# A change to a kernel

A Trainium2 kernel in Tile. Each change is traced through the code before it is run; then its result is given, and at the end why.

## The reference

~~~python
import jax, jax.numpy as jnp
from jax import lax
import numpy as np
D_MODEL = 2048
BATCH = 1
SEQ = 512
DEPTH = 1
CHUNK = 64
PLE_DIM = 256
EPS = 1e-6
ATT_HEAD_DIM = 64
ATT_WIDTH = D_MODEL // 2
ATT_HEADS = ATT_WIDTH // ATT_HEAD_DIM
BAND_CHUNKS = 9
MAX_REL_DIST = 256
GLA_HEADS = 4
GLA_WIDTH = D_MODEL // 2
GLA_DV = GLA_WIDTH // GLA_HEADS
GLA_KEY_WIDTH = GLA_WIDTH // 2
GLA_DK = GLA_KEY_WIDTH // GLA_HEADS
GLA_GATE_RANK = 16
GLA_GATE_TAU = 16.0
MIX_WIDTH = ATT_WIDTH + GLA_WIDTH
IN_SPLITS = (ATT_WIDTH, ATT_WIDTH, ATT_WIDTH,
             GLA_KEY_WIDTH, GLA_KEY_WIDTH,
             GLA_WIDTH, GLA_WIDTH,
             GLA_GATE_RANK)
IN_PROJ_WIDTH = sum(IN_SPLITS)
D_FF = 5632
CONV_WIDTH = 3
kernel_name = "hybrid_chunked_attn_gla_convffn_ple"
def rms_norm(x, w):
    xf = x.astype(jnp.float32)
    y = xf * lax.rsqrt(jnp.mean(xf * xf, axis=-1, keepdims=True) + EPS)
    return (y * w.astype(jnp.float32)).astype(x.dtype)
def split_cols(t, sizes):
    idx = [int(v) for v in np.cumsum(sizes)[:-1]]
    return jnp.split(t, idx, axis=-1)
def rel_pos_bias(table):
    q_idx = jnp.arange(CHUNK) + (BAND_CHUNKS - 1) * CHUNK
    k_idx = jnp.arange(BAND_CHUNKS * CHUNK)
    dist = jnp.clip(q_idx[:, None] - k_idx[None, :], -MAX_REL_DIST, MAX_REL_DIST) + MAX_REL_DIST
    return table[:, dist]
def chunked_band_attention(q, k, v, bias_table):
    B, T, H, hd = q.shape
    nc = T // CHUNK
    pad = (BAND_CHUNKS - 1) * CHUNK
    band = BAND_CHUNKS * CHUNK
    k_pad = jnp.pad(k, ((0, 0), (pad, 0), (0, 0), (0, 0)))
    v_pad = jnp.pad(v, ((0, 0), (pad, 0), (0, 0), (0, 0)))
    bias = rel_pos_bias(bias_table).astype(jnp.float32)[None]
    key_off = jnp.arange(band) - pad
    q_chunks = q.reshape(B, nc, CHUNK, H, hd).transpose(1, 0, 2, 3, 4)
    scale = hd ** -0.5
    neg = jnp.finfo(jnp.float32).min
    def one_chunk(args):
        c, qc = args
        start = c * CHUNK
        kb = lax.dynamic_slice_in_dim(k_pad, start, band, axis=1)
        vb = lax.dynamic_slice_in_dim(v_pad, start, band, axis=1)
        s = jnp.einsum('bqhd,bkhd->bhqk', qc, kb).astype(jnp.float32) * scale + bias
        valid = (start + key_off) >= 0
        s = jnp.where(valid[None, None, None, :], s, neg)
        pr = jax.nn.softmax(s, axis=-1).astype(vb.dtype)
        return jnp.einsum('bhqk,bkhd->bqhd', pr, vb)
    out = lax.map(one_chunk, (jnp.arange(nc), q_chunks))
    return out.transpose(1, 0, 2, 3, 4).reshape(B, T, H * hd)
def gated_linear_attention(q, k, v, log_a):
    B, T, H, dk = q.shape
    dv = v.shape[-1]
    nc = T // CHUNK
    def to_chunks(t):
        return t.reshape(B, nc, CHUNK, H, t.shape[-1]).transpose(0, 1, 3, 2, 4).astype(jnp.float32)
    qc = to_chunks(q) * (dk ** -0.5)
    kc = to_chunks(k)
    vc = to_chunks(v)
    b = jnp.cumsum(to_chunks(log_a), axis=3)
    b_last = b[:, :, :, -1:, :]
    q_dec = qc * jnp.exp(b)
    k_inv = kc * jnp.exp(-b)
    k_to_end = kc * jnp.exp(b_last - b)
    causal = jnp.tril(jnp.ones((CHUNK, CHUNK), dtype=bool))
    attn = jnp.where(causal, jnp.einsum('bnhid,bnhjd->bnhij', q_dec, k_inv), 0.0)
    o_intra = jnp.einsum('bnhij,bnhjv->bnhiv', attn, vc)
    chunk_update = jnp.einsum('bnhjd,bnhjv->bnhdv', k_to_end, vc)
    chunk_decay = jnp.exp(b_last[:, :, :, 0, :])
    def step(S, xs):
        upd, dec = xs
        return dec[..., None] * S + upd, S
    S0 = jnp.zeros((B, H, dk, dv), jnp.float32)
    _, S_prev = lax.scan(step, S0, (chunk_update.transpose(1, 0, 2, 3, 4),
                                    chunk_decay.transpose(1, 0, 2, 3)))
    S_prev = S_prev.transpose(1, 0, 2, 3, 4)
    o_inter = jnp.einsum('bnhid,bnhdv->bnhiv', q_dec, S_prev)
    o = o_intra + o_inter
    return o.transpose(0, 1, 3, 2, 4).reshape(B, T, H, dv)
def causal_depthwise_conv(u, w, bias):
    T = u.shape[1]
    up = jnp.pad(u, ((0, 0), (CONV_WIDTH - 1, 0), (0, 0)))
    y = bias
    for tap in range(CONV_WIDTH):
        y = y + up[:, tap:tap + T] * w[tap]
    return y
def setup_inputs(seed: int = 0) -> dict:
    key = jax.random.key(seed)
    ks = jax.random.split(key, 20)
    f32 = jnp.float32
    def nrm(k, shape, scale):
        return jax.random.normal(k, shape, f32) * scale
    def gain(k, shape):
        return 1.0 + 0.05 * jax.random.normal(k, shape, f32)
    return {
        "x": nrm(ks[0], (BATCH, SEQ, D_MODEL), 1.0),
        "p": nrm(ks[1], (DEPTH, BATCH, SEQ, PLE_DIM), 1.0),
        "norm_mix_w": gain(ks[2], (DEPTH, D_MODEL)),
        "w_in": nrm(ks[3], (DEPTH, D_MODEL, IN_PROJ_WIDTH), D_MODEL ** -0.5),
        "att_rel_bias": nrm(ks[4], (DEPTH, ATT_HEADS, 2 * MAX_REL_DIST + 1), 0.3),
        "w_gla_gate_up": nrm(ks[5], (DEPTH, GLA_GATE_RANK, GLA_KEY_WIDTH), GLA_GATE_RANK ** -0.5),
        "b_gla_gate": nrm(ks[6], (DEPTH, GLA_KEY_WIDTH), 0.5),
        "gla_norm_w": gain(ks[7], (DEPTH, GLA_DV)),
        "w_out": nrm(ks[8], (DEPTH, MIX_WIDTH, D_MODEL), MIX_WIDTH ** -0.5),
        "norm_ffn_w": gain(ks[9], (DEPTH, D_MODEL)),
        "w_ffn_up": nrm(ks[10], (DEPTH, D_MODEL, 2 * D_FF), D_MODEL ** -0.5),
        "w_ffn_conv": nrm(ks[11], (DEPTH, CONV_WIDTH, 2 * D_FF), CONV_WIDTH ** -0.5),
        "b_ffn_conv": nrm(ks[12], (DEPTH, 2 * D_FF), 0.02),
        "w_ffn_down": nrm(ks[13], (DEPTH, D_FF, D_MODEL), D_FF ** -0.5),
        "norm_ple_w": gain(ks[14], (DEPTH, D_MODEL)),
        "w_ple_gate": nrm(ks[15], (DEPTH, D_MODEL, D_MODEL), D_MODEL ** -0.5),
        "w_ple_proj": nrm(ks[16], (DEPTH, PLE_DIM, D_MODEL), PLE_DIM ** -0.5),
        "final_norm_w": gain(ks[17], (D_MODEL,)),
    }
def reference(x, p, norm_mix_w, w_in, att_rel_bias, w_gla_gate_up, b_gla_gate, gla_norm_w,
              w_out, norm_ffn_w, w_ffn_up, w_ffn_conv, b_ffn_conv, w_ffn_down,
              norm_ple_w, w_ple_gate, w_ple_proj, final_norm_w):
    B, T, _ = x.shape
    for i in range(DEPTH):
        h = rms_norm(x, norm_mix_w[i])
        proj = h @ w_in[i]
        q_a, k_a, v_a, q_g, k_g, v_g, r_g, gate_lr = split_cols(proj, IN_SPLITS)
        hs_a = (B, T, ATT_HEADS, ATT_HEAD_DIM)
        y_a = chunked_band_attention(q_a.reshape(hs_a), k_a.reshape(hs_a), v_a.reshape(hs_a),
                                     att_rel_bias[i])
        gate_logit = (gate_lr @ w_gla_gate_up[i] + b_gla_gate[i]).astype(jnp.float32)
        log_a = (jax.nn.log_sigmoid(gate_logit) / GLA_GATE_TAU).reshape(B, T, GLA_HEADS, GLA_DK)
        o_g = gated_linear_attention(q_g.reshape(B, T, GLA_HEADS, GLA_DK),
                                     k_g.reshape(B, T, GLA_HEADS, GLA_DK),
                                     v_g.reshape(B, T, GLA_HEADS, GLA_DV), log_a)
        o_g = rms_norm(o_g.astype(x.dtype), gla_norm_w[i]).reshape(B, T, GLA_WIDTH)
        y_g = o_g * jax.nn.silu(r_g)
        x = x + jnp.concatenate([y_a, y_g], axis=-1) @ w_out[i]
        h = rms_norm(x, norm_ffn_w[i])
        u = causal_depthwise_conv(h @ w_ffn_up[i], w_ffn_conv[i], b_ffn_conv[i])
        u_gate, u_val = jnp.split(u, 2, axis=-1)
        x = x + (jax.nn.gelu(u_gate) * u_val) @ w_ffn_down[i]
        h = rms_norm(x, norm_ple_w[i])
        g = jax.nn.sigmoid(h @ w_ple_gate[i])
        x = x + g * (p[i] @ w_ple_proj[i])
    return rms_norm(x, final_norm_w)
_drawn_inputs = setup_inputs
def setup_inputs(seed=0):
    import zlib
    import numpy as np
    out = dict(_drawn_inputs(seed))
    spreads = {}
    factors = {'gla_norm_w': 2.707, 'b_ffn_conv': 4.21, 'norm_ple_w': 21.289, 'att_rel_bias': 3.219}
    for name, (base, spread) in spreads.items():
        noise = np.random.default_rng([zlib.crc32(name.encode()), seed]).standard_normal(out[name].shape)
        drawn = base * np.exp(spread * noise) if base else spread * noise
        out[name] = __import__('jax').numpy.asarray(drawn.astype(out[name].dtype))
    for name, factor in factors.items():
        out[name] = (out[name] * factor).astype(out[name].dtype)
    return out
~~~

## The kernel

This version passes the check below. Parts that the changes do not touch are left out, as marked.

~~~python
from contextlib import ExitStack
import concourse.bass as bass
import concourse.tile as tile
from concourse import mybir
from concourse.masks import make_identity
from concourse._compat import with_exitstack
F32 = mybir.dt.float32
F32R = mybir.dt.float32r
I32 = mybir.dt.int32
AF = mybir.ActivationFunctionType
ALU = mybir.AluOpType
P = 128
T = 512
D = 2048
KD = D // P
CHUNK = 64
NCH = T // CHUNK
TT = T // P
# ... lines 19 to 38 stand in the diff
    nc.gpsimd.memset(ones, 1.0)
    epst = cp.tile([P, 1], F32, name="epst")
    nc.gpsimd.memset(epst, EPS)
    warm = cp.tile([P, 1], F32, name="warm")
    nc.scalar.activation(warm, ones[:, 0:1], AF.Copy)
    pw = pa.tile([P, T], F32, tag="aux", name="pw")
    for _ in range(11):
        nc.tensor.matmul(pw[:, :P], ones, ones, start=True, stop=True)
# ... lines 47 to 62 stand in the diff
                between()
            c = slice(i * w, (i + 1) * w)
            nc.sync.dma_start(raw[:, c], src[:, c])
            nc.scalar.activation(hi[:, c], raw[:, c], AF.Copy)
            nc.vector.tensor_tensor(lo[:, c], raw[:, c], hi[:, c].bitcast(F32), ALU.subtract)
        return hi, lo
    def mm3(po, whi, wlo, act, start, stop):
        nc.tensor.matmul(po, whi, act[:, 0, :], start=start, stop=False)
        nc.tensor.matmul(po, whi, act[:, 1, :], start=False, stop=False)
        nc.tensor.matmul(po, wlo, act[:, 0, :], start=False, stop=stop)
    def proj(po, srcs, acts, name, order=None):
        nk = len(acts)
        order = list(order or range(nk))
        per = 8
        tiles = {}
        for i, kt in enumerate(order):
            h = kt // per
            if h not in tiles:
                tiles[h] = srcs[h] if isinstance(srcs[h], tuple) else wtile(srcs[h], f"{name}_{h}")
            hi, lo = tiles[h]
            o = (kt % per) * P
            mm3(po, hi[:, o:o + P], lo[:, o:o + P], acts[kt], i == 0, i == nk - 1)
    def split(dst, src):
        nc.scalar.activation(dst[:, 0, :], src, AF.Copy)
        nc.vector.tensor_tensor(dst[:, 1, :], src, dst[:, 0, :].bitcast(F32), ALU.subtract)
    def split_scaled(dst, src, col):
        nc.scalar.activation(dst[:, 0, :], src, AF.Copy, scale=col)
        nc.vector.scalar_tensor_tensor(dst[:, 1, :], src, col, dst[:, 0, :].bitcast(F32), ALU.mult, ALU.subtract)
    def sq_acc(src, first, cl=slice(0, T)):
        if first:
            nc.scalar.activation(acc[:, cl], src, AF.Square)
        else:
            s = tp.tile([P, T], F32, tag="sq", name="sq")[:, cl]
            nc.scalar.activation(s, src, AF.Square)
            nc.vector.tensor_tensor(acc[:, cl], acc[:, cl], s, ALU.add)
# ... lines 98 to 112 left out
    def rstd_bc(rt):
        nt = rt.shape[1]
        dg = tp.tile([P, T], F32, tag="dg", name="dg", bufs=1)
        for t in range(nt):
            nc.vector.tensor_scalar(dg[:, t * P:(t + 1) * P], ident, rt[:, t:t + 1], None, ALU.mult)
        pb = psum_aux("pb")[:, :nt * P]
        nc.tensor.matmul(pb, ones, dg[:, :nt * P], start=True, stop=True)
        return pb
    def rstd_wide(sumsq, n, dst):
        c = sumsq.shape[1]
        ms = psum_aux("msw")[:, :c]
        nc.tensor.matmul(ms, ones, sumsq, start=True, stop=True)
        nc.scalar.activation(dst, ms, AF.Ln, scale=1.0 / n, bias=epst)
        a = tp.tile([P, T], F32, tag="nwa", name="nwa", bufs=1)[:, :c]
        t = tp.tile([P, T], F32, tag="dg", name="nwt", bufs=1)[:, :c]
        nc.vector.tensor_scalar(a, ms, 1.0 / n, EPS, ALU.mult, ALU.add)
        nc.scalar.activation(dst, dst, AF.Exp, scale=-0.5)
        nc.vector.tensor_tensor(t, dst, dst, ALU.mult)
        nc.vector.scalar_tensor_tensor(t, t, -0.5, a, ALU.mult, ALU.mult)
# ... lines 132 to 139 stand in the diff
    gnw = cols[:, 4 * KD + 4:4 * KD + 6]
    h1 = []
    def load_input(kt):
        if kt == 0:
            nc.sync.dma_start(cols, A["cols"])
        xt = xslot(kt, f"x0_{kt}")
        nc.sync.dma_start(xt, A["x"][kt])
        h = slot(kt, f"h1_{kt}")
        split_scaled(h, xt, nmix[:, kt:kt + 1])
        h1.append(h)
        return xt
    def vproj(src, V, start=False):
        for c in range(2):
            ps = [psum_mm(f"v{c}_{t}") for t in range(TT)]
            for kp in range(KD // 2):
                first = start and c == 0
                xs = []
                if first and kp > 0:
                    xs.append(load_input(2 * kp))
                hi, lo = wtile(src[c, kp], f"wv{c}_{kp}", 2 if first and kp < 2 else 1,
# ... lines 160 to 166 left out
                for j in range(2):
                    kt = 2 * kp + j
                    wh = hi[:, j * T:(j + 1) * T]
                    wl = lo[:, j * T:(j + 1) * T]
# ... lines 171 to 177 left out
    def first_stats():
        rstd_tok([acc], D, rtok)
        nc.scalar.activation(rb, rstd_bc(rtok), AF.Copy)
    onorm = []
    def gate_block(j):
        pr = psum_mm("pr")
        proj(pr, [A["w_blk"][24 + j, i] for i in range(2)], h1, f"wr{j}")
        r = tp.tile([P, T], F32, tag="sq", name="r")
        nc.vector.tensor_tensor(r, pr, rb, ALU.mult)
# ... lines 187 to 195 stand in the diff
            causal = gp.tile([P, P], I32, name="causal")
            nc.gpsimd.memset(causal, 1)
            nc.gpsimd.affine_select(causal, causal, pattern=[[1, P]], compare_op=ALU.is_ge, fill=0, base=0, channel_multiplier=-1)
            attn_t = []
            for i in range(2):
                t = gp.tile([P, T], F32, name=f"attnT{i}")
                nc.gpsimd.memset(t, 0.0)
                attn_t.append(t)
            V = vp.tile([P, TT, 1024], F32, tag="V", name="Vg")
# ... lines 205 to 213 stand in the diff
            nc.scalar.activation(g3[:, :, 0:16], gl3, AF.Copy)
            nc.vector.tensor_tensor(g3[:, :, 16:32], gl3, g3[:, :, 0:16].bitcast(F32), ALU.subtract)
            plr = psum_mm("plr")
            for kt in range(KD):
                w = glh[:, kt * 32:kt * 32 + P]
                nc.tensor.matmul(plr, w, h1[kt][:, 0, :], start=kt == 0, stop=False)
                nc.tensor.matmul(plr, w, h1[kt][:, 1, :], start=False, stop=kt == KD - 1)
            lr = gp.tile([P, T], F32, name="lr")[0:32]
            nc.vector.tensor_tensor(lr, plr[0:32, :], rb[0:32, :], ALU.mult)
            def gt(name, tag, bufs=1, cols=T):
                return gp.tile([P, cols], F32, tag=tag, name=name, bufs=bufs)
            def gla_proj(hd):
# ... lines 226 to 238 left out
                last = cs3[:, :, CHUNK - 1:CHUNK]
# ... lines 240 to 270 left out
            def gla_core(hd, eb, en, dd, dec2):
# ... lines 272 to 290 left out
                at = attn_t[hd % 2]
# ... lines 292 to 295 left out
                for t in range(TT - 1):
                    pu = psum_aux("pu")[:, 0:256]
# ... lines 298 to 306 left out
                for vb in range(2):
                    po = psum_aux("po")
                    for t in range(TT):
                        sl = slice(t * P, (t + 1) * P)
                        c0 = hd * 256 + vb * P
# ... lines 312 to 319 left out
                        s3 = tp.tile([P, T], F32, tag="sq", name="s3")
# ... lines 321 to 328 left out
            st = gla_proj(0)
            for hd in range(1, 4):
                nxt = gla_proj(hd)
                gla_core(hd - 1, *st)
                st = nxt
            gate_block(0)
            gate_block(1)
            gla_core(3, *st)
# ... lines 337 to 343 stand in the diff
                qf = ap.tile([P, T], F32, tag="qkf", name="qf")
                nc.vector.scalar_tensor_tensor(qf, pq, 0.125, rb, ALU.mult, ALU.mult)
                Q = [ap.tile([P, T], F32R, tag=f"Q{s}", name=f"Q{s}") for s in range(2)]
                for s in range(2):
                    a, z = s * 64, 64 - s * 64
                    nc.scalar.activation(Q[s][a:a + 64], qf[a:a + 64], AF.Copy)
                    nc.vector.tensor_tensor(Q[s][z:z + 64], qf[a:a + 64], Q[s][a:a + 64].bitcast(F32), ALU.subtract)
# ... lines 351 to 388 left out
            def att_transpose(probs):
                PT = []
                for s in range(2):
                    pt = ap.tile([P, TT, T], F32, tag=f"PT{s}", name=f"PT{s}")
# ... lines 393 to 402 left out
            def att_out(b, PT):
                py = psum_aux("py")
                for kt in range(TT):
                    for s in range(2):
                        c0 = (2 * b + s) * 64
# ... lines 408 to 414 left out
            for b in range(9):
# ... lines 416 to 419 left out
                if b > 0:
                    PT = att_transpose(probs)
                if b < 8:
                    Kh, Kl = att_k(b)
                else:
                    gate_block(3)
                if b > 0:
# ... lines 427 to 583 stand in the diff
    return np.ascontiguousarray(w.reshape(k // 1024, 8, P, m // P, P).transpose(3, 0, 2, 1, 4).reshape(m // P, k // 1024, P, 1024))
def _vblocks(w):
    import numpy as np
    return np.ascontiguousarray(w.reshape(KD // 2, 2, P, 2, T).transpose(3, 0, 2, 1, 4).reshape(2, KD // 2, P, 1024))
def _layout(x, p, norm_mix_w, w_in, att_rel_bias, w_gla_gate_up, b_gla_gate, gla_norm_w,
            w_out, norm_ffn_w, w_ffn_up, w_ffn_conv, b_ffn_conv, w_ffn_down,
            norm_ple_w, w_ple_gate, w_ple_proj, final_norm_w):
# ... lines 591 to 594 left out
    a = {
# ... lines 596 to 602 left out
        "w_v_g": _vblocks(wi[:, 4096:5120]),
        "w_gate": c(wi[:, 6144:6160].reshape(KD, P, 16).transpose(1, 0, 2).reshape(P, KD * 16)),
        "w_out": _blocks(w_out[0]),
        "w_up": _blocks(w_ffn_up[0]),
        "conv": c(np.concatenate([w_ffn_conv[0], b_ffn_conv[0][None]], axis=0).reshape(4, 2 * FB, P).transpose(2, 1, 0)),
        "w_ple_gate": _blocks(w_ple_gate[0]),
# ... lines 609 to 618 stand in the diff
def kernel(**inputs):
    import numpy as np
    import concourse.bacc as bacc
    from concourse.bass_utils import run_bass_kernel_spmd
    arrays = _layout(**{k: np.asarray(v) for k, v in inputs.items()})
    nc = bacc.Bacc("TRN2", target_bir_lowering=False, num_devices=1)
    A = {}
    for n, a in arrays.items():
        A[n] = nc.dram_tensor("in_" + n, a.shape, mybir.dt.from_np(a.dtype), kind="ExternalInput").ap()
# ... lines 628 to 633 left out
~~~

## The check

Each version is built for the chip and then run in the instruction-level simulator with its race detector on. The run must end, and the outputs must be finite and agree with the reference within bounds. A version can fail by a data race, a semaphore race, a deadlock, NaN or inf, wrong values, a read of memory that it has not written, or a refusal by the build. The simulator fills memory that was never written with NaN and refuses most reads of bytes that still belong to an earlier tile. Tile gives a tile its slot at its first write; tiles of one tag take their slots in the order in which the code first writes them, while other ready work may be reordered; a deadlock over slots is found when the kernel is built.

## Change 1, to the kernel above

~~~diff
--- before.py
+++ after.py
@@ -19,20 +19,33 @@
 EPS = 1e-6
 DFF = 5632
 FB = DFF // P
-GROUPS = (4, 8, 8, 8, 8, 8)
+CHUNKS = (16, 14, 14)
 TAU = 16.0
 NEG = -1.0e30
+OPS = ("R11", "R21", "R22", "N1", "T3", "N2", "T4")
+PRODUCTS = {"P1": ("L11", "R11", "A"), "P2": ("L12", "R21", "B"), "P6": ("S2", "N2", "A"), "P5": ("S1", "N1", "C"),
+            "P7": ("S3", "T3", "A"), "P3": ("S4", "R22", "C"), "P4": ("L22", "T4", "A")}
+PLAIN = ("P1", "P2", "P6", "P5", "P7", "P3", "P4")
+LATE_B = ("P1", "P3", "P6", "P5", "P7", "P2", "P4")
+HALVES = ("P1", "P2", "P6", "P7", "P4", "P5", "P3")
+RINGS = {"wr": ("r0", "r1", "r2"), "wh": ("h0", "h1", "h2"), "wl": ("l0", "l1", "l2"), "u": ("u0", "u1"),
+         "c": ("c0", "c1"), "x": ("x0", "x1")}
+PAIR_TAGS = ("r3", "r4", "r5", "r6", "r7", "u0", "u1", "c0")
+LATE = ("c1", "x0", "x1")
+RAW = ("L11", "L12", "S1", "S2", "S3", "S4", "L22")
 @with_exitstack
 def encoder_block(ctx: ExitStack, tc: tile.TileContext, A, out):
     nc = tc.nc
     PSUM = bass.MemoryType.PSUM
     cp = ctx.enter_context(tc.tile_pool(name="const", bufs=1))
-    hp = ctx.enter_context(tc.tile_pool(name="h", bufs=1))
-    xp = ctx.enter_context(tc.tile_pool(name="x", bufs=1))
-    wp = ctx.enter_context(tc.tile_pool(name="w", bufs=3))
     tp = ctx.enter_context(tc.tile_pool(name="tmp", bufs=2))
-    pm = ctx.enter_context(tc.tile_pool(name="pm", bufs=4, space=PSUM))
-    pa = ctx.enter_context(tc.tile_pool(name="pa", bufs=4, space=PSUM))
+    pg = ctx.enter_context(tc.tile_pool(name="pages", bufs=1))
+    dp = ctx.enter_context(tc.tile_pool(name="dram", bufs=1, space=bass.MemoryType.DRAM))
+    hctx = ExitStack()
+    hp = hctx.enter_context(tc.tile_pool(name="h", bufs=1))
+    pctx = ExitStack()
+    pm = pctx.enter_context(tc.tile_pool(name="pm", bufs=4, space=PSUM))
+    pa = pctx.enter_context(tc.tile_pool(name="pa", bufs=4, space=PSUM))
     ident = cp.tile([P, P], F32, name="ident")
     make_identity(nc, ident)
     ones = cp.tile([P, P], F32, name="ones")
@@ -47,16 +60,26 @@
     acc = cp.tile([P, T], F32, name="acc")
     rb = cp.tile([P, T], F32, name="rb")
     rtok = cp.tile([P, TT], F32, name="rtok")
+    cw = cp.tile([P, 2 * FB, 4], F32, name="cw")
+    counts = {}
+    def page(ring, name, dt=F32, shape=(P, 1024)):
+        tags = RINGS[ring]
+        i = counts.get(ring, 0)
+        counts[ring] = i + 1
+        tag = tags[i % len(tags)]
+        return page_pool(tag).tile(list(shape), dt, tag=tag, name=name)
+    late = []
+    def page_pool(tag):
+        return late[0] if tag in LATE else pg
+    aux = [lambda name: pa.tile([P, T], F32, tag="aux", name=name)]
     def psum_mm(name):
         return pm.tile([P, T], F32, tag="mm", name=name)
     def psum_aux(name):
-        return pa.tile([P, T], F32, tag="aux", name=name)
-    def wtile(src, name, parts=1, between=None, dst=None):
+        return aux[0](name)
+    def wtile(src, name, parts=1, between=None):
         n = src.shape[1]
-        raw = wp.tile([P, 1024], F32, tag="wr", name=name + "_r")
-        if dst is None:
-            dst = [wp.tile([P, 1024], F32R, tag=t, name=name + t) for t in ("wh", "wl")]
-        hi, lo = dst
+        raw = page("wr", name + "_r")
+        hi, lo = page("wh", name + "_h", F32R), page("wl", name + "_l", F32R)
         w = n // parts
         for i in range(parts):
             if i and between is not None:
@@ -132,8 +155,9 @@
         nc.vector.scalar_tensor_tensor(dst, t, 1.5, dst, ALU.add, ALU.mult)
     def slot(i, name, dt=F32R):
         return hp.tile([P, 2, T], dt, tag=f"h{i}", name=name)
+    pairs = [pg.tile([P, 2, T], F32, tag=t, name=f"pair_{t}") for t in PAIR_TAGS]
     def xslot(i, name):
-        return xp.tile([P, T], F32, tag=f"x{i}", name=name)
+        return pairs[i % 8][:, i // 8, :]
     cols = cp.tile([P, 4 * KD + 6], F32, name="cols")
     nmix, nffn, nple, nfin = (cols[:, i * KD:(i + 1) * KD] for i in range(4))
     bgate = cols[:, 4 * KD:4 * KD + 4]
@@ -187,9 +211,9 @@
         nc.scalar.activation(r, r, AF.Silu)
         nc.vector.tensor_tensor(onorm[j], onorm[j], r, ALU.mult)
     with ExitStack() as mix:
-        vp = mix.enter_context(tc.tile_pool(name="v", bufs=1))
+        vp = mix.enter_context(tc.tile_pool(name="v", bufs=1, side="right"))
         with ExitStack() as gctx:
-            gp = gctx.enter_context(tc.tile_pool(name="gla", bufs=1))
+            gp = gctx.enter_context(tc.tile_pool(name="gla", bufs=1, side="right"))
             reset = gp.tile([P, T], F32, name="reset")
             nc.gpsimd.memset(reset, 1.0)
             nc.gpsimd.memset(reset.rearrange("p (c j) -> p c j", j=CHUNK)[:, :, 0:1], 0.0)
@@ -205,9 +229,9 @@
             vproj(A["w_v_g"], V, True)
             up2 = gp.tile([P, T], F32, name="up2")[0:32]
             nc.sync.dma_start(up2, A["gate_up"])
-            gl = wp.tile([P, 1024], F32, tag="wr", name="wgate_r")
+            gl = page("wr", "wgate_r")
             nc.sync.dma_start(gl[:, :256], A["w_gate"])
-            glh = wp.tile([P, 1024], F32R, tag="wh", name="glh")
+            glh = page("wh", "glh", F32R)
             nc.scalar.activation(glh[:, KD * 32:KD * 32 + 96], attn_t[0][:, 0:96], AF.Copy)
             gl3 = gl[:, :256].rearrange("p (k r) -> p k r", r=16)
             g3 = glh[:, :KD * 32].rearrange("p (k r) -> p k r", r=32)
@@ -337,7 +361,7 @@
         Va = vp.tile([P, TT, 1024], F32, tag="V", name="Va")
         ya = []
         with ExitStack() as actx:
-            ap = actx.enter_context(tc.tile_pool(name="att", bufs=1))
+            ap = actx.enter_context(tc.tile_pool(name="att", bufs=1, side="right"))
             def att_q(b):
                 pq = psum_mm("pqa")
                 proj(pq, [A["w_blk"][b, i] for i in range(2)], h1, f"wqa{b}")
@@ -427,157 +451,397 @@
                     att_out(b - 1, PT)
                 if b < 8:
                     probs = att_probs(b, Q, Kh, Kl)
-    fp = ctx.enter_context(tc.tile_pool(name="ffn", bufs=1))
-    def gslot(j, name, dt=F32R):
-        return fp.tile([P, 2, T], dt, tag=f"g{j}", name=name)
-    ymix = []
-    for b in range(8):
-        g = gslot(b, f"ya_s{b}")
-        split(g, ya[b])
-        ymix.append(g)
+    late.append(ctx.enter_context(tc.tile_pool(name="late", bufs=1, side="right", reuse_waits="tile")))
+    xa = ctx.enter_context(tc.tile_pool(name="xa", bufs=1, side="right", reuse_waits="tile"))
+    def scratch(name, shape):
+        return dp.tile(list(shape), F32, name=name)
+    def operand_scratch(name, kb):
+        n = (min(4, kb), kb - 4)
+        return {(op, g): dp.tile([P, n[g] * 256], F32, name=f"{name}_{op}{g}") for op in OPS for g in range(2)}
+    def store_operand(xd, op, k, src):
+        c = k % 4 * 256
+        nc.sync.dma_start(xd[op, k // 4][:, c:c + 256], src)
+    def store_pair(xd, k, a, b, parts=None):
+        t = page("x", "tp").rearrange("p (o t) -> p o t", o=4)
+        a0, a1, b0, b1 = a[:, 0:256], a[:, 256:512], b[:, 0:256], b[:, 256:512]
+        store_operand(xd, "R11", k, a0)
+        store_operand(xd, "R21", k, b0)
+        store_operand(xd, "R22", k, b1)
+        nc.vector.tensor_tensor(t[:, 0, :], a0, a1, ALU.subtract)
+        store_operand(xd, "N1", k, t[:, 0, :])
+        nc.vector.tensor_tensor(t[:, 1, :], b1, a1, ALU.subtract)
+        store_operand(xd, "T3", k, t[:, 1, :])
+        nc.vector.scalar_tensor_tensor(t[:, 2, :], t[:, 0, :], -1.0, b1, ALU.mult, ALU.subtract)
+        store_operand(xd, "N2", k, t[:, 2, :])
+        nc.vector.scalar_tensor_tensor(t[:, 3, :], t[:, 2, :], -1.0, b0, ALU.mult, ALU.subtract)
+        store_operand(xd, "T4", k, t[:, 3, :])
+    mixd = operand_scratch("mix", 8)
+    def mix_pair(b):
+        store_pair(mixd, b, pairs[b][:, 0, :], pairs[b][:, 1, :])
+    for b in range(4):
+        mix_pair(b)
     for j in range(4, 8):
         gate_block(j)
-    for j in range(8):
-        h = slot(j, f"yg_s{j}")
-        split(h, onorm[j])
-        ymix.append(h)
-    xr = []
-    for kt in range(KD):
-        t = xslot(kt, f"x1_{kt}")
-        nc.sync.dma_start(t, A["x"][kt])
-        xr.append(t)
-    h2 = []
-    for m in range(KD):
-        po = psum_mm("pout")
-        order = None if m < KD - 1 else list(range(8, 16)) + list(range(8))
-        proj(po, [A["w_out"][m, i] for i in range(2)], ymix, f"wo{m}", order)
-        nc.vector.tensor_tensor(xr[m], po, xr[m], ALU.add)
-        h = slot((m + 8) % KD, f"h2_{m}")
-        split_scaled(h, xr[m], nffn[:, m:m + 1])
-        sq_acc(xr[m], m == 0)
-        h2.append(h)
-    cw = fp.tile([P, 2 * FB, 4], F32, name="cw")
+        mix_pair(j)
+    hctx.close()
+    xb = ctx.enter_context(tc.tile_pool(name="xb", bufs=1, reuse_waits="tile"))
+    X_TAGS = [(op, g) for op in ("R11", "R21", "N2", "N1", "T3", "R22", "T4") for g in range(2)]
+    def xtile(op, g, name, dt=F32R):
+        pool = xa if X_TAGS.index((op, g)) < 6 else xb
+        return pool.tile([P, 2, 1024], dt, tag=f"{op}{g}", name=name)
     nc.sync.dma_start(cw, A["conv"])
-    upad = []
-    for s in range(2):
-        for i in range(2):
-            u = fp.tile([P, T + 2], F32, name=f"u{s}{i}")
-            nc.vector.memset(u[:, 0:2], 0.0)
-            upad.append(u)
-    h3 = [None] * KD
-    f0 = 0
-    for gi, ng in enumerate(GROUPS):
-        g = []
-        for j in range(ng):
-            f = f0 + j
-            conv = []
+    pt = xtile("R22", 1, "pT", F32)[:, 0, :].rearrange("p (k t) -> p k t", k=2)
+    nc.sync.dma_start(pt, A["p"].rearrange("k p t -> p k t"))
+    ps_ = xtile("T4", 1, "ps").rearrange("p h (k t) -> p k h t", k=2)
+    for k in range(2):
+        split(ps_[:, k], pt[:, k, :])
+    ppd = scratch("ppd", (8, 2, P, T))
+    for m4 in range(4):
+        hi, lo = wtile(A["w_ple_proj"][m4], f"wpp{m4}")
+        for i in range(0, 4, 2):
+            o = xtile(("R22", "T4")[i // 2], 0, "pp", F32)[:, 0, :].rearrange("p (s t) -> p s t", s=2)
             for s in range(2):
-                blk = s * FB + f
-                pu = psum_mm("pup")
-                proj(pu, [A["w_up"][blk, i] for i in range(2)], h2, f"wu{blk}")
-                if f == 0 and s == 0:
-                    rstd_wide(acc, D, rb)
-                u = upad[2 * s + f % 2]
-                nc.vector.tensor_tensor(u[:, 2:], pu, rb, ALU.mult)
-                c = fp.tile([P, T], F32, tag=f"c{s}", name=f"c{s}", bufs=2)
-                nc.scalar.activation(c, u[:, 2:], AF.Identity, scale=cw[:, blk, 2:3], bias=cw[:, blk, 3:4])
-                nc.vector.scalar_tensor_tensor(c, u[:, 1:T + 1], cw[:, blk, 1:2], c, ALU.mult, ALU.add)
-                nc.vector.scalar_tensor_tensor(c, u[:, 0:T], cw[:, blk, 0:1], c, ALU.mult, ALU.add)
-                conv.append(c)
-            nc.scalar.activation(conv[0], conv[0], AF.Gelu_apprx_tanh)
-            nc.vector.tensor_tensor(conv[1], conv[0], conv[1], ALU.mult)
-            gs = gslot(j, f"g{gi}_{j}")
-            split(gs, conv[1])
-            g.append(gs)
-        last = gi == len(GROUPS) - 1
-        for m in range(KD):
-            po = psum_mm("pdn")
-            proj(po, [A[f"w_dn{gi}"][m]], g, f"wd{gi}_{m}")
-            nc.vector.tensor_tensor(xr[m], po, xr[m], ALU.add)
-            if last:
-                h = slot(m, f"h3_{m}")
-                split_scaled(h, xr[m], nple[:, m:m + 1])
-                sq_acc(xr[m], m == 0)
-                h3[m] = h
-        f0 += ng
-    ps_ = []
-    for k in range(2):
-        t = fp.tile([P, T], F32, tag="r", name="pT", bufs=2)
-        nc.sync.dma_start(t, A["p"][k])
-        s = gslot(k, f"pT{k}")
-        split(s, t)
-        ps_.append(s)
-    def ple_mm(m, cl, proj_w, gate_w):
-        n = cl.stop - cl.start
-        pp = psum_aux("pp")[:, :n]
-        for k in range(2):
-            c0 = ((m % 4) * 2 + k) * P
-            mm3(pp, proj_w[0][:, c0:c0 + P], proj_w[1][:, c0:c0 + P], ps_[k][:, :, cl], k == 0, k == 1)
-        pg = psum_mm("pg")[:, :n]
-        proj(pg, gate_w, [h[:, :, cl] for h in h3], f"wpg{m}")
-        return pp, pg
-    def ple_add(m, cl, pp, pg):
-        n = cl.stop - cl.start
-        s = fp.tile([P, T], F32, tag="c0", name="sg", bufs=2)[:, :n]
-        nc.vector.tensor_tensor(s, pg, rb[:, cl], ALU.mult)
-        nc.scalar.activation(s, s, AF.Sigmoid)
-        nc.vector.tensor_tensor(s, pp, s, ALU.mult)
-        nc.vector.tensor_tensor(xr[m][:, cl], xr[m][:, cl], s, ALU.add)
-    def gate_src(m):
-        return [A["w_ple_gate"][m, i] for i in range(2)]
-    full = slice(0, T)
-    lo_half, hi_half = slice(0, T // 2), slice(T // 2, T)
-    for m in range(KD - 2):
-        if m % 4 == 0:
-            dst = None
-            if m == KD - 4:
-                dst = [gslot(6 + i, f"wpp_{i}").rearrange("p a t -> p (a t)") for i in range(2)]
-            pw_ = wtile(A["w_ple_proj"][m // 4], f"wpp{m}", dst=dst)
-        pp, pg = ple_mm(m, full, pw_, gate_src(m))
-        if m == 0:
+                m = 4 * m4 + i + s
+                pp = psum_mm("pp")
+                for k in range(2):
+                    c0 = ((i + s) * 2 + k) * P
+                    mm3(pp, hi[:, c0:c0 + P], lo[:, c0:c0 + P], ps_[:, k], k == 0, k == 1)
+                nc.scalar.activation(o[:, s, :], pp, AF.Copy)
+                nc.sync.dma_start(ppd[m % 8, m // 8], o[:, s, :])
+    pctx.close()
+    pp_ = ctx.enter_context(tc.tile_pool(name="banks", bufs=1, space=PSUM, reuse_waits="tile"))
+    nbank = [0]
+    def aux_bank(name):
+        nbank[0] += 1
+        return pp_.tile([P, T], F32, tag=f"b{6 + nbank[0] % 2}", name=name)
+    aux[0] = aux_bank
+    class Stage:
+        def __init__(self, name, units, kb, xd, weights, after, first=PLAIN, last=PLAIN, begin=None):
+            self.name, self.kb, self.xd, self.weights, self.after = name, kb, xd, weights, after
+            self.begin = begin or (lambda u: None)
+            self.n = (4, kb - 4)
+            self.x = {}
+            self.units = [Unit(self, u, first if i == 0 else last if i == len(units) - 1 else PLAIN)
+                          for i, u in enumerate(units)]
+            self.units[-1].last = True
+            self.units[0].first = True
+        def prepare(self, op, g):
+            w = self.n[g] * 256
+            t = xtile(op, g, f"{self.name}_{op}{g}")
+            self.x[op, g] = t
+            raw = t[:, 1, :w]
+            nc.sync.dma_start(raw.bitcast(F32), self.xd[op, g])
+            nc.scalar.activation(t[:, 0, :w], raw.bitcast(F32), AF.Copy)
+            nc.vector.tensor_tensor(raw, raw.bitcast(F32), t[:, 0, :w].bitcast(F32), ALU.subtract)
+    class Unit:
+        def __init__(self, stage, u, order):
+            self.stage, self.u, self.order = stage, u, order
+            self.first = self.last = False
+            self.w = {}
+            self.uses = dict(L11=2, L12=2, S1=2, S2=2, S3=1, S4=1, L22=1)
+            self.seen = set()
+            self.banks = {}
+    def base(unit):
+        return 7 * unit.index
+    def raw_page(unit, name):
+        s = base(unit) + RAW.index(name)
+        t = pg.tile([P, 1024], F32, tag=f"r{s % 8}", name=name.lower())
+        unit.w[name] = t
+        return t
+    def load(s):
+        i, j = divmod(s, 7)
+        if i >= len(units):
+            return
+        unit, name = units[i], RAW[j]
+        n = unit.stage.kb * P
+        src = lambda q: unit.stage.weights(unit.u, q)
+        if name in ("L11", "L12", "L22"):
+            nc.sync.dma_start(raw_page(unit, name)[:, :n], src(name))
+        elif name in ("S1", "S3"):
+            t = raw_page(unit, name)[:, :n]
+            nc.sync.dma_start(t, src("L21"))
+            nc.gpsimd.dma_start(t, src("L22" if name == "S1" else "L11"), accum_op=ALU.add)
+    def used(unit, name):
+        unit.uses[name] -= 1
+        if unit.uses[name] == 0:
+            load(base(unit) + RAW.index(name) + 8)
+    def ensure(unit, name):
+        if name not in ("S2", "S4") or name in unit.w:
+            return
+        p, q = {"S2": ("S1", "L11"), "S4": ("S2", "L12")}[name]
+        ensure(unit, p)
+        n = unit.stage.kb * P
+        t = raw_page(unit, name)
+        nc.vector.tensor_tensor(t[:, :n], unit.w[p][:, :n], unit.w[q][:, :n], ALU.add)
+        used(unit, p)
+        used(unit, q)
+    def prep(i):
+        if i >= len(steps):
+            return
+        unit, prod = steps[i]
+        name = PRODUCTS[prod][0]
+        n = unit.stage.kb * P
+        ensure(unit, name)
+        raw = unit.w[name]
+        hi, lo = page("wh", "wh", F32R), page("wl", "wl", F32R)
+        nc.scalar.activation(hi[:, :n], raw[:, :n], AF.Copy)
+        nc.vector.tensor_tensor(lo[:, :n], raw[:, :n], hi[:, :n].bitcast(F32), ALU.subtract)
+        unit.w[prod] = hi, lo
+        used(unit, name)
+        if i + 1 < len(steps):
+            nxt, np_ = steps[i + 1]
+            ensure(nxt, PRODUCTS[np_][0])
+    def bank(unit, name):
+        if name not in unit.banks:
+            if name == "D":
+                unit.banks[name] = aux_bank("accD")
+            else:
+                tag = "ABC".index(name) + 3 * (unit.index % 2)
+                unit.banks[name] = pp_.tile([P, T], F32, tag=f"b{tag}", name="acc" + name)
+            return unit.banks[name], True
+        return unit.banks[name], False
+    def product(unit, prod):
+        _, op, b = PRODUCTS[prod]
+        if prod == "P3" and "P5" not in unit.seen:
+            b = "D"
+        unit.seen.add(prod)
+        t, fresh = bank(unit, b)
+        t = t[:, 0:256]
+        hi, lo = unit.w[prod]
+        st = unit.stage
+        kb = st.kb
+        for k in range(kb):
+            x = st.x[op, k // 4]
+            c = slice(k % 4 * 256, k % 4 * 256 + 256)
+            w = slice(k * P, k * P + P)
+            end = k == kb - 1
+            kw = {} if fresh else {"skip_group_check": True}
+            nc.tensor.matmul(t, hi[:, w], x[:, 0, c], start=fresh and k == 0, stop=False, **kw)
+            nc.tensor.matmul(t, hi[:, w], x[:, 1, c], start=False, stop=False, **kw)
+            nc.tensor.matmul(t, lo[:, w], x[:, 0, c], start=False, stop=end, **kw)
+        if not hasattr(unit, "o"):
+            unit.o = page("u", "u").rearrange("p (s t) -> p s t", s=2)
+            unit.have = set()
+        q = {"P1": [("C11", 1)], "P2": [("C11", 1)], "P6": [("C12", 1)], "P5": [("C22", -1)],
+             "P7": [("C22", -1)], "P3": [("C12", 1)], "P4": [("C21", -1)]}[prod]
+        if prod == "P5" and "P3" in unit.seen:
+            q = q + [("C12", 1)]
+        for quarter, sign in q:
+            s, h = int(quarter[1]) - 1, int(quarter[2]) - 1
+            dst = unit.o[:, s, 256 * h:256 * h + 256]
+            if quarter not in unit.have:
+                unit.have.add(quarter)
+                nc.scalar.activation(dst, t, AF.Copy, scale=float(sign))
+            else:
+                nc.vector.tensor_tensor(dst, dst, t, ALU.add if sign > 0 else ALU.subtract)
+    x_in = A["x"].rearrange("(s m) p t -> m p s t", s=2)
+    streams = [x_in] + [scratch(f"x{i}d", (8, P, 2, T)) for i in range(1, 4)]
+    h2d, h3d = operand_scratch("h2", 8), operand_scratch("h3", 8)
+    gd = [operand_scratch(f"g{i}", n // 2) for i, n in enumerate(CHUNKS)]
+    x3d = scratch("x3d", (8, P, 2, T))
+    def load_x(src, unit):
+        unit.xs = page("c", "xs").rearrange("p (s t) -> p s t", s=2)
+        nc.sync.dma_start(unit.xs, src[unit.u])
+    def squares(t, first):
+        for s in range(2):
+            sq_acc(t[:, s, :], first and s == 0)
+    def residual(dst, unit):
+        nc.vector.tensor_tensor(unit.xs, unit.o, unit.xs, ALU.add)
+        nc.sync.dma_start(dst[unit.u], unit.xs)
+    def normed(xd, col, unit):
+        m = unit.u
+        for s in range(2):
+            nc.scalar.activation(unit.o[:, s, :], unit.xs[:, s, :], AF.Copy, scale=col[:, m + 8 * s:m + 8 * s + 1])
+        store_pair(xd, m, unit.o[:, 0, :], unit.o[:, 1, :])
+    def residual_quarters(dst, xd, col, unit):
+        m = unit.u
+        t = page("x", "tp").rearrange("p (o t) -> p o t", o=4)
+        for s, h, op in ((0, 0, "R11"), (1, 1, "R22"), (0, 1, None), (1, 0, "R21")):
+            c = slice(256 * h, 256 * h + 256)
+            nc.vector.tensor_tensor(unit.xs[:, s, c], unit.o[:, s, c], unit.xs[:, s, c], ALU.add)
+            nc.scalar.activation(unit.o[:, s, c], unit.xs[:, s, c], AF.Copy, scale=col[:, m + 8 * s:m + 8 * s + 1])
+            if op:
+                store_operand(xd, op, m, unit.o[:, s, c])
+            a0, a1, b0, b1 = (unit.o[:, i // 2, 256 * (i % 2):256 * (i % 2) + 256] for i in range(4))
+            if (s, h) == (0, 1):
+                nc.vector.tensor_tensor(t[:, 0, :], a0, a1, ALU.subtract)
+                store_operand(xd, "N1", m, t[:, 0, :])
+                nc.vector.scalar_tensor_tensor(t[:, 2, :], t[:, 0, :], -1.0, b1, ALU.mult, ALU.subtract)
+                store_operand(xd, "N2", m, t[:, 2, :])
+                nc.vector.tensor_tensor(t[:, 1, :], b1, a1, ALU.subtract)
+                store_operand(xd, "T3", m, t[:, 1, :])
+            if (s, h) == (1, 0):
+                nc.vector.scalar_tensor_tensor(t[:, 3, :], t[:, 2, :], -1.0, b0, ALU.mult, ALU.subtract)
+                store_operand(xd, "T4", m, t[:, 3, :])
+        nc.sync.dma_start(dst[m], unit.xs)
+    def after_norm(src_dst, xd, col):
+        def after(unit):
+            first = unit.first
+            if unit.last:
+                return [lambda: residual_quarters(src_dst, xd, col, unit), lambda: squares(unit.xs, first)], True
+            return [None, lambda: residual(src_dst, unit), lambda: squares(unit.xs, first),
+                    lambda: normed(xd, col, unit)], False
+        return after
+    def after_add(dst):
+        def after(unit):
+            return [None, lambda: residual(dst, unit)], False
+        return after
+    rb2 = rb[:, None, :].broadcast_to([P, 2, T])
+    held = {}
+    def after_up(unit):
+        f, c = unit.u, None
+        tasks = []
+        def scale():
+            if unit.first:
+                rstd_wide(acc, D, rb)
+            nc.vector.tensor_tensor(unit.o, unit.o, rb2, ALU.mult)
+            unit.c = page("c", "cv").rearrange("p (s t) -> p s t", s=2)
+        def tap(s, j):
+            blk = s * FB + f
+            u, c = unit.o[:, s, :], unit.c[:, s, :]
+            if j == 2:
+                nc.scalar.activation(c, u, AF.Identity, scale=cw[:, blk, 2:3], bias=cw[:, blk, 3:4])
+            else:
+                d = 2 - j
+                nc.vector.scalar_tensor_tensor(c[:, d:], u[:, :T - d], cw[:, blk, j:j + 1], c[:, d:], ALU.mult, ALU.add)
+        def gate():
+            nc.scalar.activation(unit.c[:, 0, :], unit.c[:, 0, :], AF.Gelu_apprx_tanh)
+            g = unit.c[:, 1, :]
+            nc.vector.tensor_tensor(g, unit.c[:, 0, :], g, ALU.mult)
+            ci, k, second = unit.slot
+            if not second:
+                held[0] = g
+            else:
+                store_pair(gd[ci], k, held[0], g)
+        tasks.append(scale)
+        for s in range(2):
+            tasks.append(lambda s=s: [tap(s, 2), tap(s, 1), tap(s, 0)])
+        tasks.append(gate)
+        return tasks, False
+    def begin_gate(unit):
+        load_x(streams[3], unit)
+        unit.pp = page("x", "ppl").rearrange("p (s t) -> p s t", s=2)
+        nc.sync.dma_start(unit.pp, ppd[unit.u].rearrange("s p t -> p s t"))
+    def gated(unit, c=slice(0, T)):
+        o, w = unit.o[:, :, c], c.stop - c.start
+        if unit.first:
             rstd_wide(acc, D, rb)
-        ple_add(m, full, pp, pg)
-        sq_acc(xr[m], m == 0)
-    kept = []
-    for m in (KD - 2, KD - 1):
-        tiles = []
-        for i in range(2):
-            dst = None
-            if m == KD - 2:
-                dst = [gslot(2 + 2 * i + j, f"wpg_{i}{j}").rearrange("p a t -> p (a t)") for j in range(2)]
-            tiles.append(wtile(A["w_ple_gate"][m, i], f"wpg{m}_{i}", dst=dst))
-        kept.append(tiles)
-        ple_add(m, lo_half, *ple_mm(m, lo_half, pw_, tiles))
-        sq_acc(xr[m][:, lo_half], False, lo_half)
-    def rms_tokens(parts, name):
+        nc.vector.tensor_tensor(o, o, rb[:, None, c].broadcast_to([P, 2, w]), ALU.mult)
+        nc.scalar.activation(o, o, AF.Sigmoid)
+        nc.vector.tensor_tensor(o, o, unit.pp[:, :, c], ALU.mult)
+        nc.vector.tensor_tensor(unit.xs[:, :, c], unit.xs[:, :, c], o, ALU.add)
+        for s in range(2):
+            sq_acc(unit.xs[:, s, c], unit.first and s == 0, c)
+    def after_gate(unit):
+        def finished():
+            gated(unit)
+            nc.sync.dma_start(x3d[unit.u], unit.xs)
+        return [None, finished], False
+    blk2 = lambda w: lambda m, q: w[m + 8 * (q[1] == "2"), int(q[2]) - 1]
+    stages = [Stage("wo", list(range(8)), 8, mixd, blk2(A["w_out"]), after_norm(streams[1], h2d, nffn),
+                    begin=lambda u: load_x(streams[0], u))]
+    order, f0, slots = [], 0, {}
+    for ci, n in enumerate(CHUNKS):
+        for k in range(n // 2):
+            for second in range(2):
+                f = f0 + k + second * n // 2
+                order.append(f)
+                slots[f] = (ci, k, second)
+        f0 += n
+    stages.append(Stage("up", order, 8, h2d, lambda f, q: A["w_up"][f + FB * (q[1] == "2"), int(q[2]) - 1], after_up,
+                        first=LATE_B))
+    for u in stages[1].units:
+        u.slot = slots[u.u]
+    mids = streams[1:3] + [scratch("x2d_", (8, P, 2, T)), streams[3]]
+    for ci, n in enumerate(CHUNKS):
+        stages.append(Stage(f"dn{ci}", list(range(8)), n // 2, gd[ci], blk2(A[f"w_dn{ci}"]),
+                            after_add(mids[ci + 1]) if ci < 2 else after_norm(streams[3], h3d, nple),
+                            begin=lambda u, s=mids[ci]: load_x(s, u)))
+    stages.append(Stage("pg", list(range(8)), 8, h3d, blk2(A["w_ple_gate"]), after_gate, first=LATE_B, last=HALVES,
+                        begin=begin_gate))
+    units = [u for st in stages for u in st.units]
+    steps = []
+    for i, u in enumerate(units):
+        u.index = i
+        steps += [(u, p) for p in u.order]
+    for s in range(8):
+        load(s)
+    for op in [PRODUCTS[p][1] for p in stages[0].units[0].order]:
+        for g in range(2):
+            stages[0].prepare(op, g)
+    prep(0)
+    prep(1)
+    pending = []
+    x3 = {}
+    def rms_tokens(parts):
         rt = tp.tile([P, TT], F32, tag="rt", name="rt")[:, :2]
         rstd_tok(parts, D, rt)
-        pb = rstd_bc(rt)
-        rf = fp.tile([P, T], F32, tag="r", name=name, bufs=2)[:, :T // 2]
-        nc.scalar.activation(rf, pb, AF.Copy)
-        return pb, rf
-    def finish(cl, pb, rf, slots):
-        for m4 in range(4):
-            o = slots(m4)
-            for i in range(4):
-                m = 4 * m4 + i
-                if i == 3:
-                    nc.gpsimd.tensor_scalar(xr[m][:, cl], xr[m][:, cl], nfin[:, m:m + 1], None, ALU.mult)
-                    nc.gpsimd.tensor_tensor(o[:, i, :], xr[m][:, cl], rf, ALU.mult)
-                else:
-                    nc.vector.scalar_tensor_tensor(o[:, i, :], xr[m][:, cl], nfin[:, m:m + 1], pb, ALU.mult, ALU.mult)
-                if i % 2 == 1:
-                    nc.sync.dma_start(out[m - 1:m + 1, :, cl].rearrange("m p t -> p m t"), o[:, i - 1:i + 1, :])
-    pb0, rf0 = rms_tokens([acc[:, lo_half]], "rf0")
-    ple_add(KD - 2, hi_half, *ple_mm(KD - 2, hi_half, pw_, kept[0]))
-    sq_acc(xr[KD - 2][:, hi_half], False, hi_half)
-    ple_add(KD - 1, hi_half, *ple_mm(KD - 1, hi_half, pw_, kept[1]))
-    sq = tp.tile([P, T], F32, tag="sq", name="sq")[:, hi_half]
-    nc.scalar.activation(sq, xr[KD - 1][:, hi_half], AF.Square)
-    pb1, rf1 = rms_tokens([acc[:, hi_half], sq], "rf1")
-    finish(lo_half, rf0, rf0,
-           lambda m4: wp.tile([P, 1024], F32, tag="wr", name=f"out{m4}").rearrange("p (b t) -> p b t", t=T // 2))
-    finish(hi_half, pb1, rf1, lambda m4: gslot(2 + m4, f"fin{m4}", F32).rearrange("p a (b t) -> p (a b) t", t=T // 2))
+        return rstd_bc(rt)
+    def reload(i):
+        t = xtile(("R11", "R21")[i // 2], i % 2, "x3", F32)
+        for j in range(2):
+            m = 2 * i + j
+            if m < 7:
+                x3[m] = t[:, j, :].rearrange("p (s t) -> p s t", s=2)
+                nc.sync.dma_start(x3[m], x3d[m])
+    out2 = out.rearrange("(s m) p t -> m p s t", s=2)
+    def finish(c, pb):
+        for m in range(8):
+            t = x3[m]
+            for s in range(2):
+                b = m + 8 * s
+                nc.vector.scalar_tensor_tensor(t[:, s, c], t[:, s, c], nfin[:, b:b + 1], pb, ALU.mult, ALU.mult)
+            nc.sync.dma_start(out2[m][:, :, c], t[:, :, c])
+    for i, (unit, prod) in enumerate(steps):
+        j = i % 7
+        st = unit.stage
+        if j == 0 and not unit.first:
+            st.begin(unit)
+        prep(i + 2)
+        final = unit is units[-1]
+        si = stages.index(st)
+        if (unit.last or unit.first) and si + unit.last < len(stages):
+            nxt = stages[si + 1] if unit.last else st
+            if (unit.last and si + 1 < len(stages)) or (unit.first and si > 0):
+                at = j if unit.last else 7 + j
+                done = {PRODUCTS[p][1]: n for n, p in enumerate(stages[stages.index(nxt) - 1].units[-1].order)}
+                for n, p in enumerate(nxt.units[0].order):
+                    op = PRODUCTS[p][1]
+                    for g in range(2):
+                        when = max(done[op] + 1, 2 * n + 1 if n < 3 else n + 4)
+                        if when == at and (op, g) not in nxt.x:
+                            nxt.prepare(op, g)
+        product(unit, prod)
+        if pending:
+            left = 7 - j
+            for _ in range(-(-len(pending) // left)):
+                task = pending.pop(0)
+                if task:
+                    task()
+        if j == 6 and unit.first:
+            st.begin(unit)
+        if final and prod in ("P1", "P2"):
+            for n in range(2):
+                reload(2 * (prod == "P2") + n)
+        if final and prod == "P4":
+            lo_half = slice(0, 256)
+            gated(unit, lo_half)
+            x3[unit.u] = unit.xs
+            pb0 = rms_tokens([acc[:, lo_half]])
+        if j == 6 and not final:
+            tasks, now = st.after(unit)
+            assert not pending
+            if now:
+                for t in tasks:
+                    if t:
+                        t()
+            else:
+                pending = list(tasks)
+    hi_half = slice(256, T)
+    gated(unit, hi_half)
+    pb1 = rms_tokens([acc[:, hi_half]])
+    finish(lo_half, pb0)
+    finish(hi_half, pb1)
 def _blocks(w):
     import numpy as np
     k, m = w.shape
@@ -609,10 +873,10 @@
         "w_ple_proj": c(w_ple_proj[0].reshape(2, P, 4, 4, P).transpose(2, 1, 3, 0, 4).reshape(4, P, 1024)),
     }
     f0 = 0
-    for gi, ng in enumerate(GROUPS):
-        wd = w_ffn_down[0][f0 * P:(f0 + ng) * P]
-        a[f"w_dn{gi}"] = c(wd.reshape(ng, P, KD, P).transpose(2, 1, 0, 3).reshape(KD, P, ng * P))
-        f0 += ng
+    for ci, n in enumerate(CHUNKS):
+        wd = w_ffn_down[0][f0 * P:(f0 + n) * P]
+        a[f"w_dn{ci}"] = c(wd.reshape(2, n // 2, P, KD, P).transpose(3, 0, 2, 1, 4).reshape(KD, 2, P, n // 2 * P))
+        f0 += n
     pos = np.arange(P)[:, None] + (T - P) - np.arange(T)[None, :]
     a["bias"] = c(att_rel_bias[0][:, np.clip(pos, -256, 256) + 256])
     return a
~~~

### Trace

1. The diff, in order.
- Constants: `GROUPS` becomes `CHUNKS = (16, 14, 14)`; tables for seven-product block multiplication and for the page rings.
- Pools: `xp`, `wp`, `fp` go; `pg` (pages), DRAM pool `dp`, and closable `hctx`, `pctx` come.
- `page()` deals tags round robin; `wtile` uses it; `cw` moves to `const`.
- `xslot` returns half of a `pairs` tile; `v`, `gla`, `att` pools move to `side="right"`.
- The tail (w_out, FFN, PLE, final norm) is replaced by `Stage`/`Unit` code with DRAM scratch for operands and residuals, PSUM tags b0 to b7, and a step loop.
- `_layout` stores `w_dn{ci}` by half blocks.

2. Is the algebra right? `S1`=L21+L22, `S2`=S1+L11, `S3`=L21+L11, `S4`=S2+L12. `store_pair` gives N1=a0-a1, T3=b1-a1, N2=-N1-b1, T4=-N2-b0. With the first block row of weights negated, these are the Winograd sums. C11=P1+P2, C12=P1+P6+P5+P3, C22=-(P1+P6+P7+P5), C21=-(P1+P6+P7+P4). Under `PLAIN`, bank A holds P1, then P1+P6, then P1+P6+P7, then all four, and bank C holds P5, then P5+P3; each `q` list fits. `LATE_B` puts P3 into bank D and adds P5 to C12 separately. `HALVES` does P4 fifth, so C11 and C21 (the low token half) are complete for `gated(unit, lo_half)`. The algebra holds.

3. Do the PSUM bits hold? One group lives in each bank: A, B, C at b0 to b5 by unit parity, D at b6 or b7. `start=fresh and k == 0` clears once; later products use `start=False`, so bits set by the first product make them add. The Trainium skill's PSUM page allows a synchronised read in mid group. DVE adds take one PSUM input. No fault here.

4. Space with late and xa open and hp still open. `const`: 512+512+32+32+2048+2048+32+1408+288 = 6912 bytes. `tmp`: sq 4096, dg 2048, nwa 2048, rt 64, plus small tags in omitted lines, about 8300. `pages`: r0-r7, h0-h2, l0-l2, u0, u1, c0 = 17 × 4096 = 69632. `h`: 65536. `late`: 12288. `xa`: 6 × 8192 = 49152. The sum is about 211820 against about 212,800. It fits by about 1 KiB on visible lines; the `tmp` tags in lines 98 to 112 are not shown.

5. Rings. `prep(i + 2)` precedes `product(i)`, so three wh/wl pairs are live, as many as the ring has. Raw slot s%8: `used` calls `load(s + 8)` when the last use is issued. For S2 of unit i, s-8 is S1 of unit i-1, consumed by earlier preps. For S4 it is S3 of unit i-1. L11 of unit i follows L22 of unit i-2. The use counts (L11 2, L12 2, S1 2, S2 2, S3 1, S4 1, L22 1) agree with PRODUCTS plus `ensure`. No slot cycle here. Ring `c`: up holds two `cv` pages until `store_pair`, then the next; closed by `store_pair(gd[ci], k, held[0], g)` preceding the third page.

6. The name `"x3d"`: `scratch(f"x{i}d"...)` for i in 1..3 creates x1d, x2d, x3d, and later `x3d = scratch("x3d", ...)` repeats the name without a tag in a pool of one buffer. Would they share a slot? If they did, the first write of the second would wait for unit 7's load from `streams[3]`, which stands later in code behind the `c` ring, a cycle. The passing code only shows that differently named untagged tiles (`attnT0`, `attnT1`) stay apart; it has no visible repeat. This stays possible, not certain.

7. The operand reloads between stages. What does `prepare` read, and when is it written? `prepare` issues `nc.sync.dma_start(raw.bitcast(F32), self.xd[op, g])` over the full width `self.n[g] * 256`. For `up`, `xd` is `h2d`; g=1 holds blocks k=4..7, 1024 columns.
The writers of `h2d` are `normed` for wo units 0 to 6 and `residual_quarters` for unit 7.

8. Times for wo to up. In wo's last unit, `unit.last` is true, si=0, `nxt` is up, `at = j`. `done` comes from PLAIN: R11:0, R21:1, N2:2, N1:3, T3:4, R22:5, T4:6. For up's first unit (`LATE_B`), n=0 is P1 with op R11: `when = max(0 + 1, 2*0 + 1)` = 1. At j=1 the loop `for g in range(2)` calls `prepare("R11", 0)` and `prepare("R11", 1)`.

9. What stands in `h2d["R11",1]` at that point? k=4 and k=5 were stored in earlier units. Unit 6 left four pending tasks `[None, residual, squares, normed]`; one is popped per step after `product`, at j=0,1,2,3, so `normed` of k=6 is issued at j=3. Unit 7's operand is stored by `residual_quarters` only after `if j == 6 and not final`. Both come after the j=1 read in program order.

10. Could a dependency repair this? Tile orders a read after writes already traced. A write traced afterwards becomes the later access in a write-after-read pair. So columns 512:1024 of `h2d["R11",1]` are read before any instruction writes them. No earlier initialisation of this DRAM tile exists: `operand_scratch` only calls `dp.tile`. Does a later prepare refresh them? `(op, g) not in nxt.x` stops a second one. So the R11 operand for k=6 and k=7 comes from unwritten memory.

11. The other ops in that boundary: R22 has when=max(6,3)=6, read at j=6 before `residual_quarters`, so k=7 is missing there too. N2, n=2: max(3,5)=5, again missing k=7. The same pattern recurs at dn2 to pg with `h3d`. The up to dn0 boundary and dn0 to dn1, dn1 to dn2 are safe at first sight, as `gd` chunks are mostly complete; the last pair of `gd[2]` is stored long before dn2.

12. Weighing. The early read in steps 8 to 10 is on every schedule, because it is fixed by program order: half of `h2d["R11",1]` is read before it is written, and that memory holds NaN. The repeated `x3d` name could stop the build earlier with a slot cycle, but only if the two tiles share a slot. The tight SBUF total is a lesser risk. The forecast is a read of never written memory, with NaN as the form in which it could be reported.

Verdict before the run: it reads memory that it has not written, or goes out of bounds (chance of passing: 5 in 100).

### Result

The version produced NaN or inf.

~~~text
NonfiniteError: h2_R111_5257 has 65536 nan elements, 50%
~~~

## Trying a fix

Steps 8 to 10 found it. `h2_R111` is R11 of `h2d`, g=1; its 65536 NaN elements are 128 × 512, columns 512:1024, blocks 6 and 7. A repair must read g=1 after wo's and dn2's last stores, yet before its product; g=0 is complete.

~~~diff
--- before.py
+++ after.py
@@ -809,5 +809,6 @@
                     op = PRODUCTS[p][1]
                     for g in range(2):
-                        when = max(done[op] + 1, 2 * n + 1 if n < 3 else n + 4)
+                        when = max(done[op] + 1, 2 * n + 1 if n < 3 else n + 4,
+                                   7 * g * (nxt.name in ("up", "pg")))
                         if when == at and (op, g) not in nxt.x:
                             nxt.prepare(op, g)
~~~

At 7, `residual_quarters` has already stored block 7, and `normed` stored block 6 at 3. The prepare still stands before `product`, and operand n is needed only at 7 + n, so none is missed. Both norm boundaries, up and pg, are covered. No tile or byte is added, and the build already accepted the slots. The later stages have not been simulated yet, so a hidden race or wrong value there is the main risk. Chance of passing: 77 in 100.

The patched version passed the check.

The run confirms that with group 1 held back to step 7 the whole check passes, so the stages behind the first NaN hold too; the patched version was not run on a chip. The patch cures the fault. It gives up the early loads of group 1 of R11, N2 and R22 at wo to up and dn2 to pg, and keeps the earlier steps of group 0 and of the dn stages. The move at dn2 to pg was not tested alone.

## Why change 1 failed

The rule is that Tile orders a read after the writes to its bytes already traced, so a load traced ahead of a store to the bytes that it reads does not wait for that store. The deciding order is in the code. A chip would be harmed as well (not run): it would multiply whatever the DRAM held. Before the change the normed blocks `h2` and `h3` stayed in SBUF tiles, each written by `split_scaled` before any `proj` that read it.

The trace in hindsight. Steps 8 to 10 decided it. Step 11 recounts too: R22 at max(6, 3) = 6 and N2 at max(3, 5) = 5, both lacking k=7, and the same at dn2 to pg. The patched version moves group 1 of all of these to 7. It keeps the repeated name `x3d` of step 6 and the SBUF allocation of step 4, so both doubts close for the build and simulator. Step 4's sum leaned on left-out lines for the `tmp` tags, and step 6 on a guess about untagged names.

To carry over. When a stage loop preloads the next stage's operands from scratch, compare the step of each load with the step at which the last unit's deferred tasks store each block, counting the pending list and the final unit's after-step work.
